# A change to a kernel

A Trainium2 kernel in Tile for eight cores. Each change is traced through the code before it is run; then its result is given, and at the end why.

## The inputs

From the reference program:

~~~python
D_MODEL = 2048
BATCH = 1
SEQ = 256
DEPTH = 1
CHUNK = 64
N_MEM = 256
RET_WIDTH = D_MODEL // 2
RET_HEADS = 8
RET_HEAD_DIM = RET_WIDTH // RET_HEADS
LRU_WIDTH = D_MODEL - RET_WIDTH
LRU_BLOCKS = 8
LRU_BLOCK_DIM = LRU_WIDTH // LRU_BLOCKS
CONV_WIDTH = 4
LRU_C = 8.0
IN_COLS = 4 * RET_WIDTH + 2 * LRU_WIDTH
XATTN_HEADS = 4
XATTN_HEAD_DIM = D_MODEL // XATTN_HEADS
PEER_HEADS = 8
PEER_N_KEYS = 128
PEER_N_EXPERTS = PEER_N_KEYS * PEER_N_KEYS
PEER_QUERY_DIM = 256
PEER_HALF = PEER_QUERY_DIM // 2
PEER_TOPK = 16
PEER_BLOCK = 128
ROPE_BASE = 10000.0
NORM_EPS = 1e-6
GN_EPS = 1e-5
kernel_name = 'hybrid_retention_rglru_peer_layer'
~~~

The reference program's inputs, by name, type and shape, before any split over the cores:

~~~text
x: bfloat16 [1, 256, 2048]
mem: bfloat16 [1, 256, 2048]
mix_norm_g: bfloat16 [1, 2048]
w_in: bfloat16 [1, 2048, 6144]
ret_gn_g: bfloat16 [1, 1024]
conv_w: bfloat16 [1, 4, 1024]
conv_b: bfloat16 [1, 1024]
w_rg: bfloat16 [1, 8, 128, 128]
b_rg: bfloat16 [1, 8, 128]
w_ig: bfloat16 [1, 8, 128, 128]
b_ig: bfloat16 [1, 8, 128]
lru_lambda: bfloat16 [1, 1024]
lru_norm_g: bfloat16 [1, 1024]
w_out: bfloat16 [1, 2048, 2048]
xattn_norm_g: bfloat16 [1, 2048]
mem_norm_g: bfloat16 [1, 2048]
w_xq: bfloat16 [1, 2048, 2048]
w_xk: bfloat16 [1, 2048, 2048]
w_xv: bfloat16 [1, 2048, 2048]
w_xo: bfloat16 [1, 2048, 2048]
ffn_norm_g: bfloat16 [1, 2048]
peer_w_q: bfloat16 [1, 2048, 2048]
peer_sub_keys: bfloat16 [1, 8, 2, 128, 128]
peer_u: bfloat16 [1, 16384, 2048]
peer_v: bfloat16 [1, 16384, 2048]
final_norm_g: bfloat16 [2048]
~~~

## The kernel

This version passes the check below. Parts that the changes do not touch are left out, as marked.

~~~python
import ml_dtypes
import numpy as np
import concourse.bass as bass
from concourse import mybir
from concourse.kernels.custom_comms.operand import DstId, remote_transfer
from concourse.libnrt import PhysicalAddress, get_dma_mask_from_physical, logical_to_physical_core_id
F32 = mybir.dt.float32
BF = mybir.dt.bfloat16
FH = mybir.dt.float16
U32 = mybir.dt.uint32
AF = mybir.ActivationFunctionType
ALU = mybir.AluOpType
AX = mybir.AxisListType
KB = 1024
GROUPS = [list(range(8))]
def dump(nc, name, ap):
    pass
def input_shard_spec():
    s8 = ("core_a", "core_b", "hbm")
    s4 = ("core_a", "core_b")
    return {
        "ret_gn_g": (None, s8),
# ... lines 23 to 48 left out
        same = (i[:, None] // 64) == (i[None, :] // 64)
# ... lines 50 to 68 left out
def kernel(tc, ins, outs):
# ... lines 70 to 76 left out
    V, S, P, T, Y = nc.vector, nc.scalar, nc.gpsimd, nc.tensor, nc.sync
# ... lines 78 to 81 left out
    with (
# ... lines 83 to 85 left out
        tc.psum_pool(name="mm", bufs=4) as mmp,
        tc.psum_pool(name="tp", bufs=2) as tpp,
        tc.psum_pool(name="acc", bufs=2) as accp,
    ):
        def at(shape, dt, name, kb, sub=0):
            return big.tile(shape, dt, name=name, offset=kb * KB + sub)
        def w_(shape, dt, name):
            return wk.tile(shape, dt, name=name)
        def mm(shape, dt=F32):
            return mmp.tile(shape, dt, name="mm")
        def tp(shape, dt=BF):
            return tpp.tile(shape, dt, name="tp")
        def acc(shape, dt=F32):
            return accp.tile(shape, dt, name="acc")
        def loader(eng, tile3, src3, nsplit):
            k = tile3.shape[1] // nsplit
            for i in range(nsplit):
                eng.dma_start(out=tile3[:, i * k:(i + 1) * k, :], in_=src3[:, i * k:(i + 1) * k, :])
        paced = []
        def pace(ins):
            if len(paced) >= 3:
                tc.add_manual_dep(ins.ins if hasattr(ins, "ins") else ins, (paced[-3]).name, mybir.DependencyInfo(
                    mybir.DependencyClass.Sync, mybir.DependencyReason.DATA), reason="pace")
            paced.append(ins.ins if hasattr(ins, "ins") else ins)
        def ploader(tile3, src3, nsplit):
            k = tile3.shape[1] // nsplit
            for i in range(nsplit):
                pace(Y.dma_start(out=tile3[:, i * k:(i + 1) * k, :], in_=src3[:, i * k:(i + 1) * k, :]))
        xT = at([128, 16, 256], BF, "xT", 88)
        mT = at([128, 16, 256], BF, "mT", 96)
        for i in range(2):
            Y.dma_start_transpose(out=xT[:, i * 8:i * 8 + 8, :], in_=ins["x"][0][:, i * 1024:(i + 1) * 1024])
        bfc = w_([128, 448], BF, "bfc")
        S.dma_start(out=bfc[:], in_=d_bfc[:, :])
# ... lines 120 to 124 left out
        def vload(nm, t, r, n, off):
            a = ins[nm]
            if nm in ("conv_w", "b_rg", "b_ig"):
                src = a[0]
            elif nm in ("xattn_norm_g", "ffn_norm_g"):
                src = a[0].rearrange("(p k) -> k p", k=2)
            else:
                src = a[0].rearrange("(k p) -> k p", p=128)
            (S if off == 0 else Y).dma_start(out=t[r:r + n, :], in_=src)
            row_of[nm] = off + r
        vload("mix_norm_g", vec, 0, 16, 0)
        vload("mem_norm_g", vec, 16, 16, 0)
        win = at([128, 16, 6, 128], BF, "win", 0)
        wsrc = ins["w_in"][0].rearrange("(k p) (s h c) -> p k s h c", p=128, s=6, h=8)
        def load_win(s, parts=1):
            n = 16 // parts
            for i in range(parts):
                Y.dma_start(out=win[:, i * n:i * n + n, s, :],
                            in_=wsrc[:, i * n:i * n + n, s, bass.ds(pid_y, 1), :].rearrange("p k o c -> p k (o c)"))
# ... lines 144 to 149 left out
        wrg = at([128, 2, 128], BF, "wrg", 126)
        Y.dma_start(out=wrg[:, 0, :], in_=ins["w_rg"][0, 0])
        Y.dma_start(out=wrg[:, 1, :], in_=ins["w_ig"][0, 0])
        load_win(1)
        cs = at([128, 2, 256], F32, "cs", 120)
        Y.dma_start(out=cs[:], in_=d_cs[:, :, :])
# ... lines 156 to 159 left out
        load_win(2)
        dtab = at([128, 2, 256], F32, "dtab", 122)
        Y.dma_start(out=dtab[:], in_=d_dt[bass.ds(pid_y, 1), :, :, :].rearrange("o p j i -> p (o j) i"))
        for i in range(2):
            Y.dma_start_transpose(out=mT[:, i * 8:i * 8 + 8, :], in_=ins["mem"][0][:, i * 1024:(i + 1) * 1024])
        for s in (5, 3):
            load_win(s)
        xsl = w_([128, 2, 256], BF, "xsl")
        for t in range(2):
            Y.dma_start(out=xsl[:, t, :], in_=ins["x"][0, t * 128:(t + 1) * 128, bass.ds(pid_y * 256, 256)])
        wxk = at([128, 16, 256], BF, "wxk", 104)
        loader(Y, wxk, ins["w_xk"][0].rearrange("(k p) n -> p k n", p=128), 2)
        wout = at([128, 16, 256], BF, "wout", 160)
        loader(Y, wout, ins["w_out"][0].rearrange("(k p) n -> p k n", p=128), 2)
        wxv = at([128, 16, 256], BF, "wxv", 114)
        ploader(wxv, ins["w_xv"][0].rearrange("(k p) n -> p k n", p=128), 8)
        idh = w_([128, 128], FH, "idh")
        Y.dma_start(out=idh[:], in_=d_idh[:, :])
        wxq = at([128, 16, 512], BF, "wxq", 144)
        par_y = pid_y % 2
        wxq4 = wxq[:].rearrange("p (r c) n -> p r c n", c=2)
        xq4 = ins["w_xq"][0].rearrange("(r p c) n -> p r c n", p=128, c=2)
        for i in range(2):
            r4_ = slice(i * 4, i * 4 + 4)
            for c in range(2):
                pace(Y.dma_start(out=wxq4[:, r4_, c, 0:256], in_=xq4[:, r4_, c, bass.ds(par_y * 256, 256)]))
                pace(Y.dma_start(out=wxq4[:, r4_, c, 256:512], in_=xq4[:, r4_, c, bass.ds(256 - par_y * 256, 256)]))
        wxo = at([128, 16, 256], BF, "wxo", 168)
        ploader(wxo, ins["w_xo"][0].rearrange("(k p) n -> p k n", p=128), 4)
        f32c = w_([128, 256], F32, "f32c")
        idf, blk = f32c[:, 0:128], f32c[:, 128:256]
        P.tensor_copy(idf, idb)
        P.tensor_copy(blk, bfc[:, 320:448])
        ones_bf = w_([128, 128], BF, "ones_bf")
        V.memset(ones_bf[:], 1.0)
        ones_f = w_([128, 128], F32, "ones_f")
        V.memset(ones_f[:], 1.0)
        vecT = w_([128, 48], F32, "vecT")
        vtp = tp([128, 32])
        T.transpose(vtp[:], vec[:], idb[0:32, 0:32])
        V.tensor_copy(vecT[:, 0:32], vtp[:])
        def col(nm, k=0):
            c = row_of[nm] + k
            return vecT[:, c:c + 1]
        expo = w_([128, 1], F32, "expo")
        P.memset(expo[:], -0.5)
        rs_n = [0]
        def rsqrt_(dst, src, scale, eps):
            rs_n[0] += 1
            w = w_([128, 2], F32, "rsw%d" % rs_n[0])[:, 0:src.shape[1]]
            V.tensor_scalar(w, src, scale, eps, ALU.mult, ALU.add)
            P.tensor_tensor(dst, w, expo[:, 0:1].to_broadcast([128, src.shape[1]]), ALU.pow)
        def row_bc(colt, dst, kb=186):
            dg = at([128, 2, 128], F32, "dg%s" % colt.name, kb)
            for t in range(2):
                V.tensor_scalar(dg[:, t, :], idf, colt[:, t:t + 1], None, ALU.mult)
            for t in range(2):
                T.matmul(dst[:, t * 128:(t + 1) * 128], ones_f[:], dg[:, t, :], start=True, stop=True)
        last_mm = [None]
        def proj(s, lo=True):
            ps = mm([128, 256])
            for dc in range(16):
                last_mm[0] = T.matmul(ps[:], win[:, dc, s, :], xh[:, dc, :], start=(dc == 0), stop=(not lo and dc == 15))
                if lo:
                    T.matmul(ps[:], win[:, dc, s, :], xl[:, dc, :], start=False, stop=(dc == 15))
            return ps
        def split_pair(xt, hi, lo, sq, gname, tag, first=None, after=None):
            pc = accp.tile([128, 2], F32, name="acc")
            def square(gq):
                g4 = slice(gq * 4, gq * 4 + 4)
                if gq == 3 and tag == "x":
                    S.activation(sq[:, g4, :], xt[:, g4, :], AF.Square)
                else:
                    P.tensor_tensor(sq[:, g4, :], xt[:, g4, :], xt[:, g4, :], ALU.mult)
            def gain(dc):
                c = row_of[gname] + dc
                return vecT[:, c:c + 1]
            def high(dc):
                if dc % 4 < 3 or (tag == "m" and dc < 8):
                    S.activation(hi[:, dc, :], xt[:, dc, :], AF.Copy, scale=gain(dc))
                else:
                    V.tensor_scalar(hi[:, dc, :], xt[:, dc, :], gain(dc), None, ALU.mult)
            def low(dc):
                V.scalar_tensor_tensor(lo[:, dc, :], xt[:, dc, :], gain(dc), hi[:, dc, :], ALU.mult, ALU.subtract)
            for gq in range(4):
                square(gq)
                for dc in range(gq * 4, gq * 4 + 4):
                    if after is not None and gq >= 2:
                        with tc.issue_after(after[0].ins), tc.issue_after(after[1].ins):
                            high(dc)
                            low(dc)
                    else:
                        high(dc)
                        low(dc)
            fst = first() if first else None
            for t in range(2):
                for dc in range(16):
                    T.matmul(pc[:, t:t + 1], sq[:, dc, t * 128:(t + 1) * 128], ones_bf[:, 0:1], start=(dc == 0), stop=(dc == 15))
            rt = w_([128, 2], F32, tag + "_rt")
            rsqrt_(rt[:], pc[:], 1.0 / 2048, 1e-6)
            return rt, fst
        def stat_bc(rt, tag):
            rbp = mm([128, 256])
            row_bc(rt, rbp)
            rbc = at([128, 256], F32, tag + "_rbc", 191) if tag == "x" else w_([128, 256], F32, tag + "_rbc")
            S.copy(rbc[:], rbp[:])
            return rbc
        xh = at([128, 16, 256], FH, "xh", 24)
        xl = at([128, 16, 256], FH, "xl", 32)
        sqx = at([128, 16, 256], BF, "sqx", 184)
        rx_t, xps = split_pair(xT, xh, xl, sqx, "mix_norm_g", "x", lambda: proj(4))
        qps_ = proj(0)
        rx_bc = stat_bc(rx_t, "x")
        vtp2 = tp([128, 16])
        T.transpose(vtp2[:, 0:8], vec2[:], idb[0:8, 0:8])
        V.tensor_copy(vecT[:, 32:40], vtp2[:, 0:8])
        vtp3 = tp([128, 16])
        T.transpose(vtp3[:, 0:6], vec3[:], idb[0:6, 0:6])
        V.tensor_copy(vecT[:, 40:46], vtp3[:, 0:6])
        lam = w_([128, 6], F32, "lam")
        S.activation(lam[:, 0:1], col("lru_lambda"), AF.Abs)
        S.activation(lam[:, 1:2], lam[:, 0:1], AF.Exp, scale=-1.0)
        S.activation(lam[:, 2:3], lam[:, 1:2], AF.Ln, bias=1.0)
        V.tensor_scalar(lam[:, 3:4], col("lru_lambda"), 0.0, None, ALU.min)
# ... lines 284 to 295 left out
        def fw(shape, name, i):
            return at(shape, F32, name, 56 + i if i < 8 else 72 + i)
        def rotary(ps, name, i):
            r_ = fw([128, 256], name, i)
            b_ = fw([128, 256], name + "b", i + 1)
            V.tensor_tensor(r_[:], ps[:], csr[:, 0, :], ALU.mult)
            V.tensor_tensor(b_[0:64, :], ps[64:128, :], csr[64:128, 1, :], ALU.mult)
            V.tensor_tensor(b_[64:128, :], ps[0:64, :], csr[0:64, 1, :], ALU.mult)
            V.tensor_tensor(r_[:], r_[:], b_[:], ALU.add)
            return r_
        xbp = fw([128, 260], "xbp", 12)
        V.memset(xbp[:, 0:4], 0.0)
        V.tensor_tensor(xbp[:, 4:260], xps[:], rx_bc[:], ALU.mult)
        xc = fw([128, 256], "xc", 14)
        V.tensor_scalar(xc[:], xbp[:, 1:257], col("conv_w", 0), col("conv_b"), ALU.mult, ALU.add)
# ... lines 311 to 315 left out
        qr = rotary(qps_, "qr", 0)
        kps = proj(1)
        th = []
        for gi in range(2):
            ps = mm([128, 256])
            T.matmul(ps[:], wrg[:, gi, :], xcp[:, 0, :], start=True, stop=False)
            T.matmul(ps[:], wrg[:, gi, :], xcp[:, 1, :], start=False, stop=True)
            t_ = fw([128, 256], "th%d" % gi, 10 + gi)
            S.activation(t_[:], ps[:], AF.Tanh, bias=hb[:, gi:gi + 1], scale=0.5)
            th.append(t_)
        t2 = fw([128, 256], "t2", 8)
        S.activation(t2[:], th[0][:], AF.Tanh, bias=c2, scale=c2)
        aa = fw([128, 256], "aa", 9)
        S.activation(aa[:], th[0][:], AF.Exp, bias=c2, scale=c2)
        den = fw([128, 256], "den", 12)
        S.activation(den[:], aa[:], AF.Square)
        V.scalar_tensor_tensor(t2[:], den[:], 1.0, t2[:], ALU.add, ALU.mult)
        kr = rotary(kps, "kr", 2)
        S.activation(t2[:], t2[:], AF.Sqrt, scale=-1.0)
        V.scalar_tensor_tensor(xc[:], th[1][:], 1.0, xc[:], ALU.add, ALU.mult)
        V.scalar_tensor_tensor(xc[:], t2[:], 0.5, xc[:], ALU.mult, ALU.mult)
        hs = fw([128, 256], "hs", 10)
        V.tensor_tensor_scan(hs[:], aa[:], xc[:], 0.0, ALU.mult, ALU.add)
        vps = mm([128, 2, 128])
        for t in range(2):
            for dc in range(16):
                T.matmul(vps[:, t, :], xh[:, dc, t * 128:(t + 1) * 128], win[:, dc, 2, :], start=(dc == 0), stop=False)
                T.matmul(vps[:, t, :], xl[:, dc, t * 128:(t + 1) * 128], win[:, dc, 2, :], start=False, stop=(dc == 15))
        sps = mm([128, 2, 256])
        T.matmul(sps[:, 0, :], kr[:, 0:128], qr[:], start=True, stop=True)
        T.matmul(sps[:, 1, 128:256], kr[:, 128:256], qr[:, 128:256], start=True, stop=True)
        sd = fw([128, 2, 256], "sd", 4)
        V.tensor_tensor(sd[:, 0, :], sps[:, 0, :], dtab[:, 0, :], ALU.mult)
        V.tensor_tensor(sd[:, 1, 128:256], sps[:, 1, 128:256], dtab[:, 1, 128:256], ALU.mult)
        vc = fw([128, 2, 128], "vc", 6)
        vsum = w_([128, 2], F32, "vsum")
        for t in range(2):
            S.activation(vc[:, t, :], vps[:, t, :], AF.Copy, scale=rx_t[:, t:t + 1], accum_out=vsum[:, t:t + 1])
        V.tensor_scalar(vsum[:], vsum[:], -1.0 / 128, None, ALU.mult)
        for t in range(2):
            V.tensor_scalar(vc[:, t, :], vc[:, t, :], vsum[:, t:t + 1], None, ALU.add)
        yps = proj(5, False)
        gps = proj(3, False)
        ops = acc([128, 256])
        with tc.issue_after(last_mm[0].ins):
            T.matmul(ops[:], vc[:, 0, :], sd[:, 0, :], start=True, stop=False)
            T.matmul(ops[:, 128:256], vc[:, 1, :], sd[:, 1, 128:256], start=False, stop=True)
        osq = fw([128, 256], "osq", 0)
        osq_i = S.activation(osq[:], ops[:], AF.Square)
        vr = mm([128, 2])
        for t in range(2):
            T.matmul(vr[:, t:t + 1], osq[:, t * 128:(t + 1) * 128], ones_f[:, 0:1], start=True, stop=True)
        rg = w_([128, 2], F32, "rg")
        rsqrt_(rg[:], vr[:], 1.0 / 128, 1e-5)
        rgp = mm([128, 256])
        row_bc(rg, rgp)
        yb = fw([128, 256], "yb", 11)
        V.tensor_tensor(yb[:], yps[:], rx_bc[:], ALU.mult)
        y2 = fw([128, 256], "y2", 7)
        S.activation(y2[:], yb[:], AF.Square)
        V.tensor_scalar(y2[:], y2[:], 0.044715, 1.0, ALU.mult, ALU.add)
        V.tensor_tensor(y2[:], y2[:], yb[:], ALU.mult)
        with tc.issue_after(osq_i.ins):
            S.activation(y2[:], y2[:], AF.Tanh, scale=0.7978845608028654)
        V.scalar_tensor_tensor(yb[:], y2[:], 1.0, yb[:], ALU.add, ALU.mult)
        V.scalar_tensor_tensor(hs[:], hs[:], 0.5, yb[:], ALU.mult, ALU.mult)
        dump(nc, "ylru", hs[:])
        ysq = at([128, 256], BF, "ysq", 188)
# ... lines 384 to 388 left out
        def tok_sum(sqs, tile2, nt=2):
            pr = mm([128, nt])
            for t in range(nt):
                for k, sq in enumerate(sqs):
                    T.matmul(pr[:, t:t + 1], sq[:, t * 128:(t + 1) * 128], ones_bf[:, 0:1], start=(k == 0), stop=(k == len(sqs) - 1))
            V.tensor_copy(tile2, pr[:])
        row1 = w_([128, 2], F32, "row1")
# ... lines 396 to 398 left out
        gth = fw([128, 256], "gth", 3)
        S.activation(gth[:], gx[:], AF.Tanh, scale=0.5)
        V.scalar_tensor_tensor(gx[:], gth[:], 1.0, gx[:], ALU.add, ALU.mult)
        grs = fw([128, 256], "grs", 9)
        S.copy(grs[:], rgp[:])
        V.tensor_tensor(grs[:], ops[:], grs[:], ALU.mult)
        V.scalar_tensor_tensor(grs[:], grs[:], gng[:], gx[:], ALU.mult, ALU.mult)
        cret = at([128, 2, 256], BF, "cret", 184)
        cret0 = S.copy(cret[:, 0, :], grs[:])
        last_ret = V.tensor_tensor(cret[:, 1, :], grs[:], cret[:, 0, :], ALU.subtract)
        def allgather(dst, src, pat):
            with tc.collective(replica_groups=GROUPS, shared_outs=[dst], sems=1) as cc:
                (recv,) = cc.sems
                inc = cc.remote_dma_broadcast_einops(dst, src, remote_sem=recv, repeat=pat)
                cc.wait_inc(recv, inc, acquire=[dst])
        def alltoall(dst, src, pat, sizes=None):
            with tc.collective(replica_groups=GROUPS, shared_outs=[dst], sems=1) as cc:
                (recv,) = cc.sems
                inc = cc.remote_dma_broadcast_einops(dst, src, remote_sem=recv, rearrange=pat, sizes=sizes)
                cc.wait_inc(recv, inc, acquire=[dst])
        def exchange(items):
            with tc.collective(replica_groups=GROUPS, shared_outs=[it[0] for it in items], sems=len(items)) as cc:
                incs = []
                for sem, (dst, src, kind, pat) in zip(cc.sems, items):
                    incs.append(cc.remote_dma_broadcast_einops(dst, src, remote_sem=sem, **{kind: pat}))
                for sem, inc, it in zip(cc.sems, incs, items):
                    cc.wait_inc(sem, inc, acquire=[it[0]])
        gret = at([128, 8, 2, 256], BF, "gret", 64)
        glru = at([128, 8, 2, 256], BF, "glru", 72)
        grow1 = w_([128, 8, 2], F32, "grow1")
        exchange([
            (glru[:].rearrange("p r a b -> p r (a b)"), clru[:].rearrange("p a b -> p (a b)"), "repeat", "R p f -> S p R f"),
            (grow1[:], row1[:], "repeat", "R p f -> S p R f"),
            (gret[:].rearrange("p r a b -> p r (a b)"), cret[:].rearrange("p a b -> p (a b)"), "repeat", "R p f -> S p R f"),
        ])
        mh = at([128, 16, 256], FH, "mh", 40)
        ml = at([128, 16, 256], FH, "ml", 48)
        sqm = at([128, 16, 256], BF, "sqm", 176)
        rm_t, _ = split_pair(mT, mh, ml, sqm, "mem_norm_g", "m", after=(cret0, last_ret))
        wpq = at([128, 16, 256], BF, "wpq", 176)
        ploader(wpq[:].rearrange("p (r c) n -> p r c n", c=2), ins["peer_w_q"][0].rearrange("(r p c) n -> p r c n", p=128, c=2), 4)
        knat = w_([128, 2, 128], BF, "knat")
        Y.dma_start(out=knat[:], in_=ins["peer_sub_keys"][0, 0].rearrange("c k d -> k c d"))
        gf = w_([128, 512], BF, "gf")
        for db in range(4):
            Y.dma_start(out=gf[32 * db:32 * db + 32, :], in_=ins["final_norm_g"][db * 512:(db + 1) * 512].partition_broadcast(32))
        keysT = w_([128, 2, 128], BF, "keysT")
        ktp = tp([128, 2, 128])
        for c in range(2):
            T.transpose(ktp[:, c, :], knat[:, c, :], idb)
        V.tensor_copy(keysT[:], ktp[:])
        woc = wout[:].rearrange("p k (m c) -> p k c m", c=2)
        xsc = xsl[:].rearrange("p t (m c) -> p t c m", c=2)
        psr, psl = acc([128, 2, 256]), acc([128, 2, 256])
        for ct in range(2):
            for R in range(8):
                for hl in range(2):
                    T.matmul(psl[:, ct, :], woc[:, 8 + R, ct, :], glru[:, R, hl, :], start=(R == 0 and hl == 0), stop=(R == 7 and hl == 1))
        gsum = w_([128, 2], F32, "gsum")
        V.reduce_sum(gsum[:], grow1[:].rearrange("p r t -> p t r"), axis=AX.X)
        rlt = w_([128, 2], F32, "rlt")
        rsqrt_(rlt[:], gsum[:], 1.0 / 1024, 1e-6)
        rlp = mm([128, 256])
        row_bc(rlt, rlp)
        rlb = at([128, 256], F32, "rlb", 58)
        S.copy(rlb[:], rlp[:])
# ... lines 465 to 468 left out
        for ct in range(2):
            for R in range(8):
                for hl in range(2):
                    T.matmul(psr[:, ct, :], woc[:, R, ct, :], gret[:, R, hl, :], start=(R == 0 and hl == 0), stop=False)
            for t in range(2):
                last_wo = T.matmul(psr[:, ct, t * 128:(t + 1) * 128], xsc[:, t, ct, :], idb, start=False, stop=(t == 1))
            V.tensor_tensor(h1[:, ct, :], h1[:, ct, :], psr[:, ct, :], ALU.add)
            h1v = h1[:, ct, :].rearrange("p (h t) -> p h t", h=2)
            S.activation(src2[:, 0:2, ct, 0, :], h1v, AF.Copy, scale=col("xattn_norm_g", ct))
            V.scalar_tensor_tensor(src2[:, 0:2, ct, 1, :], h1v, col("xattn_norm_g", ct), src2[:, 0:2, ct, 0, :], ALU.mult, ALU.subtract)
            V.tensor_copy(src2[:, 2:4, ct], src2[:, 0:2, ct])
# ... lines 480 to 482 left out
        row2 = w_([128, 4, 2], F32, "row2")
        rp2 = mm([128, 2])
        for t in range(2):
            for ct in range(2):
                T.matmul(rp2[:, t:t + 1], hsq[:, ct, t * 128:(t + 1) * 128], ones_bf[:, 0:1], start=(ct == 0), stop=(ct == 1))
        V.tensor_copy(row2[:], rp2[:].unsqueeze(1).to_broadcast([128, 4, 2]))
        g2 = at([128, 8, 2, 2, 128], BF, "g2", 80)
        grow2 = w_([128, 8, 1], F32, "grow2")
        exchange([
            (g2[:].rearrange("p r a b t -> p r (a b t)"), src2[:].rearrange("p s a b t -> p s (a b t)"), "rearrange", "R p S f -> S p R f"),
            (grow2[:], row2[:].rearrange("p a (h f) -> p (a h) f", f=1), "rearrange", "R p S f -> S p R f"),
        ])
        kvx = at([128, 2, 1536], BF, "kvx", 120)
        for jc in range(2):
            ps = tp([128, 256], F32)
            for dc in range(16):
                lw = wxk[:, dc, jc * 128:(jc + 1) * 128]
                T.matmul(ps[:], lw, mh[:, dc, :], start=(dc == 0), stop=False)
                T.matmul(ps[:], lw, ml[:, dc, :], start=False, stop=(dc == 15))
            if jc == 0:
                rm_bc = stat_bc(rm_t, "m")
            kf = at([128, 256], F32, "kf%d" % jc, 56 + jc % 2)
            V.tensor_tensor(kf[:], ps[:], rm_bc[:], ALU.mult)
            k0 = kvx[:, 0, jc * 512:jc * 512 + 256]
            S.copy(k0, kf[:])
            V.tensor_tensor(kvx[:, 0, jc * 512 + 256:jc * 512 + 512], kf[:], k0, ALU.subtract)
        for t in range(2):
            ps = tp([128, 256], F32)
            for dc in range(16):
                T.matmul(ps[:], mh[:, dc, t * 128:(t + 1) * 128], wxv[:, dc, :], start=(dc == 0), stop=(dc == 15))
            S.activation(kvx[:, 0, 1024 + t * 256:1280 + t * 256].bitcast(FH), ps[:], AF.Copy, scale=rm_t[:, t:t + 1])
        with tc.collective(replica_groups=GROUPS, shared_outs=[kvx[:, 1, :]], sems=2) as cc:
            passed = cc.remote_sem_update_broadcast(cc.sems[1]).ins
            for arm in tc.SwitchCoreId([mybir.EngineType.Pool], n=128):
                rank = arm.logical % 8
                peer = logical_to_physical_core_id(arm.logical - rank + (rank ^ 1), 0, trn_type="TRN2")
                pa = PhysicalAddress.from_phys(peer)
                cc.remote_dma_fused([remote_transfer(
                    dst_ids=[DstId(rid=pa.rid, pnc=pa.pnc)], dma_engine_mask=get_dma_mask_from_physical(arm.pa.phys, peer),
                    remote_sem=cc.sems[0].sem, src=kvx[:, 0, :], dst=kvx[:, 1, :])])
            cc.wait_inc(cc.sems[0], 16, acquire=[kvx[:, 1, :]])
            cc.wait_inc(cc.sems[1], passed.remote_sem_inc(), acquire=[kvx[:, 1, :]])
        def kx(jc, hl):
            return kvx[:, jc // 2, (jc % 2) * 512 + hl * 256:(jc % 2) * 512 + hl * 256 + 256]
        def vx(jc, t):
            o = 1024 + t * 256 + (jc % 2) * 128
            return kvx[:, jc // 2, o:o + 128].bitcast(FH)
        qps = acc([128, 4, 128])
        for jc in range(4):
            for k in range(16):
                for hl in range(2):
                    T.matmul(qps[:, jc, :], wxq[:, k, jc * 128:(jc + 1) * 128], g2[:, k // 2, k % 2, hl, :],
                             start=(k == 0 and hl == 0), stop=(k == 15 and hl == 1))
        qpair = at([128, 4, 2, 128], BF, "qpair", 106)
        S.copy(qpair[:, :, 0, :], qps[:])
# ... lines 538 to 540 left out
        r2 = w_([128, 1], F32, "r2")
        rsqrt_(r2[:], ss2[:], 1.0 / 2048, 1e-6)
        V.tensor_scalar(r2[:], r2[:], 512.0**-0.5, None, ALU.mult)
        scp = mm([128, 256])
        for jc in range(4):
            T.matmul(scp[:], qpair[:, jc, 0, :], kx(jc, 0), start=(jc == 0), stop=False)
            T.matmul(scp[:], qpair[:, jc, 0, :], kx(jc, 1), start=False, stop=False)
            last_sc = T.matmul(scp[:], qpair[:, jc, 1, :], kx(jc, 0), start=False, stop=(jc == 3))
        sm = w_([128, 4], F32, "sm")
        V.reduce_max(sm[:, 0:1], scp[:], axis=AX.X)
        V.scalar_tensor_tensor(sm[:, 1:2], sm[:, 0:1], -1.0, r2[:], ALU.mult, ALU.mult)
        pe_ = at([128, 256], F32, "pe_", 108)
        S.activation(pe_[:], scp[:], AF.Exp, bias=sm[:, 1:2], scale=r2[:], accum_out=sm[:, 2:3])
        V.reciprocal(sm[:, 3:4], sm[:, 2:3])
        p16 = at([128, 256], FH, "p16", 110)
        V.tensor_scalar(p16[:], pe_[:], sm[:, 3:4], None, ALU.mult)
        ptp = mm([128, 2, 128], FH)
        for c in range(2):
            T.transpose(ptp[:, c, :], p16[:, c * 128:(c + 1) * 128], idh[:])
        pT = at([128, 2, 128], FH, "pT", 110, 512)
        V.tensor_copy(pT[:], ptp[:])
        ops2 = mm([128, 4, 128])
        for jc in range(4):
            for c in range(2):
                last_o = T.matmul(ops2[:, jc, :], vx(jc, c), pT[:, c, :], start=(c == 0), stop=(c == 1))
        o16 = at([128, 512], FH, "o16", 109)
        S.copy(o16[:, bass.ds(par_s * 256, 256)], ops2[:, 0:2, :].rearrange("p a b -> p (a b)"))
        V.tensor_copy(o16[:, bass.ds(256 - par_v * 256, 256)], ops2[:, 2:4, :].rearrange("p a b -> p (a b)"))
        og = at([128, 8, 512], FH, "og", 96)
        allgather(og[:], o16[:], "R p f -> S p R f")
        wxc = wxo[:].rearrange("p k (m c) -> p k c m", c=2)
        psw = acc([128, 2, 256])
        for ct in range(2):
            for j in range(16):
                hh, jc = j // 4, j % 4
                last_xo = T.matmul(psw[:, ct, :], wxc[:, j, ct, :], og[:, 2 * hh:2 * hh + 2, jc * 128:(jc + 1) * 128],
                         start=(j == 0), stop=(j == 15))
        h2 = w_([128, 2, 256], F32, "h2")
        V.tensor_tensor(h2[:], psw[:], h1[:], ALU.add)
        dump(nc, "h2", h2[:])
        src4 = at([128, 2, 256], FH, "src4", 160)
        for ct in range(2):
            V.tensor_scalar(src4[:, ct, :], h2[:, ct, :], g3s[:, ct:ct + 1], None, ALU.mult)
# ... lines 584 to 586 left out
        tok_sum([hsq2[:, 0, :], hsq2[:, 1, :]], row3[:])
        xr = at([128, 8, 2, 256], FH, "xr", 184)
        grow3 = w_([128, 8, 2], F32, "grow3")
        exchange([
# ... lines 591 to 598 left out
        for t in range(2):
            hp = mm([128, 2, 128])
            for ct in range(2):
                T.transpose(hp[:, ct, :], h2p[:, ct, t], idf)
            V.tensor_copy(hpad[:, t, bass.ds(pid_v * 256, 256)].rearrange("p (m c) -> p m c", c=2), hp[:].rearrange("p c m -> p m c"))
        pqs = acc([128, 2, 256])
        for c in range(2):
            for k in range(16):
                last_pq = T.matmul(pqs[:, c, :], wpq[:, k, c * 128:(c + 1) * 128], xr[:, k // 2, k % 2, :], start=(k == 0), stop=(k == 15))
        pq = at([128, 2, 256], FH, "pq", 163)
        S.copy(pq[:, 0, :], pqs[:, 0, :])
        V.tensor_copy(pq[:, 1, :], pqs[:, 1, :])
        g3sum = w_([128, 2], F32, "g3sum")
        V.reduce_sum(g3sum[:], grow3[:].rearrange("p r t -> p t r"), axis=AX.X)
        r3t = w_([128, 2], F32, "r3t")
        rsqrt_(r3t[:], g3sum[:], 1.0 / 2048, 1e-6)
        V.tensor_scalar(r3t[:], r3t[:], 16.0, None, ALU.mult)
        r3p = mm([128, 256])
        row_bc(r3t, r3p, 167)
        r3h = at([128, 256], FH, "r3h", 165)
        S.copy(r3h[:], r3p[:])
        xs = at([128, 16, 256], FH, "xs", 144)
        for gq in range(4):
            (P if gq == 3 else V).tensor_tensor(xs[:, gq * 4:gq * 4 + 4, :], xr[:, gq * 2:gq * 2 + 2].rearrange("p r a t -> p (r a) t"),
                            r3h[:].unsqueeze(1).to_broadcast([128, 4, 256]), ALU.mult)
        pss = acc([128, 2, 2, 128])
        for t in range(2):
            for c in range(2):
                T.matmul(pss[:, t, c, :], pq[:, c, t * 128:(t + 1) * 128], keysT[:, c, :], start=True, stop=True)
        uT = []
        def u_chunk(ec):
            us = big.tile([128, 2048], BF, name="us%d" % ec, offset=(136, 140, 64, 68, 72, 76, 88, 92)[ec % 8] * KB)
            for i in range(2):
                pace(Y.dma_start(out=us[:, i * 1024:(i + 1) * 1024], in_=ins["peer_u"][0, ec * 128:(ec + 1) * 128, i * 1024:(i + 1) * 1024]))
            ut = at([128, 8, 128, 2], BF, "uT%d" % ec, 4 * ec)
            us32, ut32 = us[:].bitcast(F32), ut[:].rearrange("p r e c -> p (r e c)").bitcast(F32)
            for half in range(2):
                ps = tp([128, 4, 128], F32)
                for k in range(4):
                    T.transpose(ps[:, k, :], us32[:, (half * 4 + k) * 128:(half * 4 + k + 1) * 128], idf)
                dst, src_ = ut32[:, half * 512:half * 512 + 512], ps[:].rearrange("p a b -> p (a b)")
                if (2 * ec + half) % 3 == 0:
                    V.tensor_copy(dst, src_)
                else:
                    S.copy(dst, src_)
            uT.append(ut)
        for lo_, hi_, after in ((0, 2, last_sc), (2, 7, last_o), (7, 12, last_xo), (12, 16, last_pq)):
            with tc.issue_after(after.ins):
                for ec in range(lo_, hi_):
                    u_chunk(ec)
        vsb = []
        for db in range(4):
            vt = at([128, 16, 512], BF, "v%d" % db, 64 + 16 * db)
            with tc.issue_after(paced[-1]):
                ploader(vt, ins["peer_v"][0].rearrange("(k p) n -> p k n", p=128)[:, :, db * 512:(db + 1) * 512], 8)
            vsb.append(vt)
        v1 = w_([128, 2, 2, 16], F32, "v1")
        ix = w_([128, 2, 2, 16], U32, "ix")
        ct_ = w_([128, 2, 16], F32, "ct_")
        cp = w_([128, 2, 16], U32, "cp")
        NEG = -1e30
# ... lines 660 to 705 left out
        for t in range(2):
            p5 = mm([16, 3, 128])
            for v in range(3):
                T.transpose(p5[:, v, :], vals[:, t, v, :], idf)
# ... lines 710 to 719 left out
        for t8 in range(4):
# ... lines 721 to 726 left out
            for hf in range(2):
                ps = mm([128, 4, 128])
                for tt in range(4):
                    last_w = T.matmul(ps[:, tt, :], ob[:, :, hf * 4 + tt], oa[:, :, hf * 4 + tt], start=True, stop=True)
                t4 = t8 * 2 + hf
                S.copy(wsv[:, t4 * 4:t4 * 4 + 4, :], ps[:])
# ... lines 733 to 735 left out
        def u_pair(k2):
            ps = acc([128, 2, 256])
            for kk in range(2):
                for dc in range(16):
                    T.matmul(ps[:, kk, :], uT[2 * k2 + kk][:, dc // 2, :, dc % 2], xs[:, dc, :], start=(dc == 0), stop=(dc == 15))
            S.activation(act[:, 2 * k2:2 * k2 + 2, :], ps[:], AF.Gelu_apprx_tanh)
# ... lines 742 to 757 left out
        def reduce_part(db):
            q = slice(32 * db, 32 * db + 32)
            for t in range(2):
                T.matmul(psf[q, :], sel[:, 32 * t:32 * t + 32], r7s[db, t][:], start=(t == 0), stop=(t == 1))
            S.activation(fsq[q, :], psf[q, :], AF.Square, accum_out=fss[q, 0:1])
            V.tensor_tensor(yo[q, :], psf[q, :], gf[q, :], ALU.mult)
# ... lines 764 to 799 left out
~~~

## The check

Each version is built for the chip and then run in the instruction-level simulator with its race detector on. The run must end, and the outputs must be finite and agree with the reference within bounds. A version can fail by a data race, a semaphore race, a deadlock, NaN or inf, wrong values, a read of memory that it has not written, or a refusal by the build. The simulator fills memory that was never written with NaN and refuses most reads of bytes that still belong to an earlier tile. Tile gives a tile its slot at its first write; tiles of one tag take their slots in the order in which the code first writes them, while other ready work may be reordered; a deadlock over slots is found when the kernel is built. The race detector takes semaphore waits and drains, with what follows from them, as order. Queue order serves between TensorE's matmuls and transposes, except in the row-tile case below; on another engine it does not order a compute instruction's write after an earlier compute instruction's read, whatever the distance. It also counts as data races, when nothing orders them, two engines on one PSUM bank and 32-partition quadrant, reads included; two matmuls from different row tiles of one tiling mode into one bank and quadrant; and two Pool instructions in which different Q7 cores both read or both write the same 16 partitions, the cores being counted from each operand's start partition. A wait on an engine's compute instruction covers its earlier compute instructions. Most reads of SBUF or PSUM bytes last written under another tensor's name are refused, padding included.

## Change 1, to the kernel above

~~~diff
--- before.py
+++ after.py
@@ -169,10 +169,10 @@
             Y.dma_start(out=xsl[:, t, :], in_=ins["x"][0, t * 128:(t + 1) * 128, bass.ds(pid_y * 256, 256)])
         wxk = at([128, 16, 256], BF, "wxk", 104)
         loader(Y, wxk, ins["w_xk"][0].rearrange("(k p) n -> p k n", p=128), 2)
+        wxv = at([128, 16, 256], BF, "wxv", 112)
+        loader(Y, wxv, ins["w_xv"][0].rearrange("(k p) n -> p k n", p=128), 2)
         wout = at([128, 16, 256], BF, "wout", 160)
-        loader(Y, wout, ins["w_out"][0].rearrange("(k p) n -> p k n", p=128), 2)
-        wxv = at([128, 16, 256], BF, "wxv", 114)
-        ploader(wxv, ins["w_xv"][0].rearrange("(k p) n -> p k n", p=128), 8)
+        ploader(wout, ins["w_out"][0].rearrange("(k p) n -> p k n", p=128), 4)
         idh = w_([128, 128], FH, "idh")
         Y.dma_start(out=idh[:], in_=d_idh[:, :])
         wxq = at([128, 16, 512], BF, "wxq", 144)
@@ -184,6 +184,13 @@
             for c in range(2):
                 pace(Y.dma_start(out=wxq4[:, r4_, c, 0:256], in_=xq4[:, r4_, c, bass.ds(par_y * 256, 256)]))
                 pace(Y.dma_start(out=wxq4[:, r4_, c, 256:512], in_=xq4[:, r4_, c, bass.ds(256 - par_y * 256, 256)]))
+        us_ = {}
+        def u_load(ec):
+            us_[ec] = big.tile([128, 2048], BF, name="us%d" % ec, offset=(136, 140, 64, 68, 72, 76, 88, 92)[ec % 8] * KB)
+            for i in range(2):
+                pace(Y.dma_start(out=us_[ec][:, i * 1024:(i + 1) * 1024], in_=ins["peer_u"][0, ec * 128:(ec + 1) * 128, i * 1024:(i + 1) * 1024]))
+        for ec in range(2):
+            u_load(ec)
         wxo = at([128, 16, 256], BF, "wxo", 168)
         ploader(wxo, ins["w_xo"][0].rearrange("(k p) n -> p k n", p=128), 4)
         f32c = w_([128, 256], F32, "f32c")
@@ -223,8 +230,7 @@
                 if lo:
                     T.matmul(ps[:], win[:, dc, s, :], xl[:, dc, :], start=False, stop=(dc == 15))
             return ps
-        def split_pair(xt, hi, lo, sq, gname, tag, first=None, after=None):
-            pc = accp.tile([128, 2], F32, name="acc")
+        def splitter(xt, hi, lo, sq, gname, tag):
             def square(gq):
                 g4 = slice(gq * 4, gq * 4 + 4)
                 if gq == 3 and tag == "x":
@@ -235,29 +241,21 @@
                 c = row_of[gname] + dc
                 return vecT[:, c:c + 1]
             def high(dc):
-                if dc % 4 < 3 or (tag == "m" and dc < 8):
+                if dc % 4 < 3 or (tag == "m" and dc < 12):
                     S.activation(hi[:, dc, :], xt[:, dc, :], AF.Copy, scale=gain(dc))
                 else:
                     V.tensor_scalar(hi[:, dc, :], xt[:, dc, :], gain(dc), None, ALU.mult)
             def low(dc):
                 V.scalar_tensor_tensor(lo[:, dc, :], xt[:, dc, :], gain(dc), hi[:, dc, :], ALU.mult, ALU.subtract)
-            for gq in range(4):
-                square(gq)
-                for dc in range(gq * 4, gq * 4 + 4):
-                    if after is not None and gq >= 2:
-                        with tc.issue_after(after[0].ins), tc.issue_after(after[1].ins):
-                            high(dc)
-                            low(dc)
-                    else:
-                        high(dc)
-                        low(dc)
-            fst = first() if first else None
-            for t in range(2):
-                for dc in range(16):
-                    T.matmul(pc[:, t:t + 1], sq[:, dc, t * 128:(t + 1) * 128], ones_bf[:, 0:1], start=(dc == 0), stop=(dc == 15))
-            rt = w_([128, 2], F32, tag + "_rt")
-            rsqrt_(rt[:], pc[:], 1.0 / 2048, 1e-6)
-            return rt, fst
+            def stat():
+                pc = accp.tile([128, 2], F32, name="acc")
+                for t in range(2):
+                    for dc in range(16):
+                        T.matmul(pc[:, t:t + 1], sq[:, dc, t * 128:(t + 1) * 128], ones_bf[:, 0:1], start=(dc == 0), stop=(dc == 15))
+                rt = w_([128, 2], F32, tag + "_rt")
+                rsqrt_(rt[:], pc[:], 1.0 / 2048, 1e-6)
+                return rt
+            return square, high, low, stat
         def stat_bc(rt, tag):
             rbp = mm([128, 256])
             row_bc(rt, rbp)
@@ -267,7 +265,14 @@
         xh = at([128, 16, 256], FH, "xh", 24)
         xl = at([128, 16, 256], FH, "xl", 32)
         sqx = at([128, 16, 256], BF, "sqx", 184)
-        rx_t, xps = split_pair(xT, xh, xl, sqx, "mix_norm_g", "x", lambda: proj(4))
+        square, high, low, stat = splitter(xT, xh, xl, sqx, "mix_norm_g", "x")
+        for gq in range(4):
+            square(gq)
+            for dc in range(gq * 4, gq * 4 + 4):
+                high(dc)
+                low(dc)
+        xps = proj(4)
+        rx_t = stat()
         qps_ = proj(0)
         rx_bc = stat_bc(rx_t, "x")
         vtp2 = tp([128, 16])
@@ -354,21 +359,45 @@
         V.tensor_scalar(vsum[:], vsum[:], -1.0 / 128, None, ALU.mult)
         for t in range(2):
             V.tensor_scalar(vc[:, t, :], vc[:, t, :], vsum[:, t:t + 1], None, ALU.add)
+        mh = at([128, 16, 256], FH, "mh", 40)
+        ml = at([128, 16, 256], FH, "ml", 48)
+        sqm = at([128, 16, 256], BF, "sqm", 176)
+        m_square, m_high, m_low, m_stat = splitter(mT, mh, ml, sqm, "mem_norm_g", "m")
+        for gq in range(4):
+            m_square(gq)
+            for dc in range(gq * 4, gq * 4 + 4):
+                if dc < 12:
+                    m_high(dc)
+                if dc < 8:
+                    m_low(dc)
+        kp = [tp([128, 256], F32), tp([128, 256], F32)]
+        def k_part(jc, lo_, hi_):
+            for dc in range(lo_, hi_):
+                lw = wxk[:, dc, jc * 128:(jc + 1) * 128]
+                T.matmul(kp[jc][:], lw, mh[:, dc, :], start=(dc == 0), stop=False)
+                last = T.matmul(kp[jc][:], lw, ml[:, dc, :], start=False, stop=(dc == 15))
+            return last
         yps = proj(5, False)
         gps = proj(3, False)
         ops = acc([128, 256])
         with tc.issue_after(last_mm[0].ins):
             T.matmul(ops[:], vc[:, 0, :], sd[:, 0, :], start=True, stop=False)
-            T.matmul(ops[:, 128:256], vc[:, 1, :], sd[:, 1, 128:256], start=False, stop=True)
+            o_last = T.matmul(ops[:, 128:256], vc[:, 1, :], sd[:, 1, 128:256], start=False, stop=True)
+        with tc.issue_after(o_last.ins):
+            k_last = k_part(0, 0, 8)
         osq = fw([128, 256], "osq", 0)
         osq_i = S.activation(osq[:], ops[:], AF.Square)
         vr = mm([128, 2])
-        for t in range(2):
-            T.matmul(vr[:, t:t + 1], osq[:, t * 128:(t + 1) * 128], ones_f[:, 0:1], start=True, stop=True)
+        with tc.issue_after(k_last.ins):
+            for t in range(2):
+                vr_last = T.matmul(vr[:, t:t + 1], osq[:, t * 128:(t + 1) * 128], ones_f[:, 0:1], start=True, stop=True)
+        with tc.issue_after(vr_last.ins):
+            k_last = k_part(1, 0, 8)
         rg = w_([128, 2], F32, "rg")
         rsqrt_(rg[:], vr[:], 1.0 / 128, 1e-5)
         rgp = mm([128, 256])
-        row_bc(rg, rgp)
+        with tc.issue_after(k_last.ins):
+            row_bc(rg, rgp)
         yb = fw([128, 256], "yb", 11)
         V.tensor_tensor(yb[:], yps[:], rx_bc[:], ALU.mult)
         y2 = fw([128, 256], "y2", 7)
@@ -431,10 +460,11 @@
             (grow1[:], row1[:], "repeat", "R p f -> S p R f"),
             (gret[:].rearrange("p r a b -> p r (a b)"), cret[:].rearrange("p a b -> p (a b)"), "repeat", "R p f -> S p R f"),
         ])
-        mh = at([128, 16, 256], FH, "mh", 40)
-        ml = at([128, 16, 256], FH, "ml", 48)
-        sqm = at([128, 16, 256], BF, "sqm", 176)
-        rm_t, _ = split_pair(mT, mh, ml, sqm, "mem_norm_g", "m", after=(cret0, last_ret))
+        for dc in range(8, 16):
+            with tc.issue_after(cret0.ins), tc.issue_after(last_ret.ins):
+                if dc >= 12:
+                    m_high(dc)
+                m_low(dc)
         wpq = at([128, 16, 256], BF, "wpq", 176)
         ploader(wpq[:].rearrange("p (r c) n -> p r c n", c=2), ins["peer_w_q"][0].rearrange("(r p c) n -> p r c n", p=128, c=2), 4)
         knat = w_([128, 2, 128], BF, "knat")
@@ -443,10 +473,19 @@
         for db in range(4):
             Y.dma_start(out=gf[32 * db:32 * db + 32, :], in_=ins["final_norm_g"][db * 512:(db + 1) * 512].partition_broadcast(32))
         keysT = w_([128, 2, 128], BF, "keysT")
-        ktp = tp([128, 2, 128])
+        ktp = mm([128, 2, 128], BF)
         for c in range(2):
             T.transpose(ktp[:, c, :], knat[:, c, :], idb)
         V.tensor_copy(keysT[:], ktp[:])
+        rm_t = m_stat()
+        rm_bc = stat_bc(rm_t, "m")
+        kvx = at([128, 2, 1536], BF, "kvx", 120)
+        vm = mm([128, 2, 256])
+        for t in range(2):
+            for dc in range(16):
+                T.matmul(vm[:, t, :], mh[:, dc, t * 128:(t + 1) * 128], wxv[:, dc, :], start=(dc == 0), stop=(dc == 15))
+            S.activation(kvx[:, 0, 1024 + t * 256:1280 + t * 256].bitcast(FH), vm[:, t, :], AF.Copy, scale=rm_t[:, t:t + 1])
+        k_part(0, 8, 16)
         woc = wout[:].rearrange("p k (m c) -> p k c m", c=2)
         xsc = xsl[:].rearrange("p t (m c) -> p t c m", c=2)
         psr, psl = acc([128, 2, 256]), acc([128, 2, 256])
@@ -492,25 +531,14 @@
             (g2[:].rearrange("p r a b t -> p r (a b t)"), src2[:].rearrange("p s a b t -> p s (a b t)"), "rearrange", "R p S f -> S p R f"),
             (grow2[:], row2[:].rearrange("p a (h f) -> p (a h) f", f=1), "rearrange", "R p S f -> S p R f"),
         ])
-        kvx = at([128, 2, 1536], BF, "kvx", 120)
         for jc in range(2):
-            ps = tp([128, 256], F32)
-            for dc in range(16):
-                lw = wxk[:, dc, jc * 128:(jc + 1) * 128]
-                T.matmul(ps[:], lw, mh[:, dc, :], start=(dc == 0), stop=False)
-                T.matmul(ps[:], lw, ml[:, dc, :], start=False, stop=(dc == 15))
-            if jc == 0:
-                rm_bc = stat_bc(rm_t, "m")
+            if jc == 1:
+                k_part(1, 8, 16)
             kf = at([128, 256], F32, "kf%d" % jc, 56 + jc % 2)
-            V.tensor_tensor(kf[:], ps[:], rm_bc[:], ALU.mult)
+            V.tensor_tensor(kf[:], kp[jc][:], rm_bc[:], ALU.mult)
             k0 = kvx[:, 0, jc * 512:jc * 512 + 256]
             S.copy(k0, kf[:])
             V.tensor_tensor(kvx[:, 0, jc * 512 + 256:jc * 512 + 512], kf[:], k0, ALU.subtract)
-        for t in range(2):
-            ps = tp([128, 256], F32)
-            for dc in range(16):
-                T.matmul(ps[:], mh[:, dc, t * 128:(t + 1) * 128], wxv[:, dc, :], start=(dc == 0), stop=(dc == 15))
-            S.activation(kvx[:, 0, 1024 + t * 256:1280 + t * 256].bitcast(FH), ps[:], AF.Copy, scale=rm_t[:, t:t + 1])
         with tc.collective(replica_groups=GROUPS, shared_outs=[kvx[:, 1, :]], sems=2) as cc:
             passed = cc.remote_sem_update_broadcast(cc.sems[1]).ins
             for arm in tc.SwitchCoreId([mybir.EngineType.Pool], n=128):
@@ -627,9 +655,9 @@
                 T.matmul(pss[:, t, c, :], pq[:, c, t * 128:(t + 1) * 128], keysT[:, c, :], start=True, stop=True)
         uT = []
         def u_chunk(ec):
-            us = big.tile([128, 2048], BF, name="us%d" % ec, offset=(136, 140, 64, 68, 72, 76, 88, 92)[ec % 8] * KB)
-            for i in range(2):
-                pace(Y.dma_start(out=us[:, i * 1024:(i + 1) * 1024], in_=ins["peer_u"][0, ec * 128:(ec + 1) * 128, i * 1024:(i + 1) * 1024]))
+            if ec not in us_:
+                u_load(ec)
+            us = us_[ec]
             ut = at([128, 8, 128, 2], BF, "uT%d" % ec, 4 * ec)
             us32, ut32 = us[:].bitcast(F32), ut[:].rearrange("p r e c -> p (r e c)").bitcast(F32)
             for half in range(2):
@@ -642,7 +670,7 @@
                 else:
                     S.copy(dst, src_)
             uT.append(ut)
-        for lo_, hi_, after in ((0, 2, last_sc), (2, 7, last_o), (7, 12, last_xo), (12, 16, last_pq)):
+        for lo_, hi_, after in ((0, 2, last_wo), (2, 7, last_o), (7, 12, last_xo), (12, 16, last_pq)):
             with tc.issue_after(after.ins):
                 for ec in range(lo_, hi_):
                     u_chunk(ec)
~~~

### Trace

1. The hunks in order.
 - (a) `wxv` moves from 114 to 112 KiB and loads unpaced. `wout` becomes paced, in four parts.
 - (b) `us0` and `us1` (136, 140 KiB) load early, on the pace chain.
 - (c) `split_pair` becomes `splitter`, returning closures. For "m", `high` runs on ScalarE for dc below 12.
 - (d) The x side calls the closures in line.
 - (e) `mh`, `ml`, `sqm` and the first m work move before `yps`. `kp` holds both `tp` slots, and half of K is interleaved with the retention matmuls.
 - (f) The rest of the m split stays after exchange 1.
 - (g) `ktp` moves to tag `mm`. `m_stat`, `stat_bc` and V (tile `vm`) now stand before the output projection, and `kvx` is first written there.
 - (h) The old K and V loops shrink.
 - (i) `u_chunk` uses the preloaded tiles, and its first pair is held by `last_wo`.

2. Does `wxv` fit? 16*256*2 = 8192 B, so it covers 112 to 120. `wxk` covers 104 to 112, `cs` 120 to 122 and `kvx` 120 to 126 (2*1536*2 = 6144 B). The new range touches none of them. The old range, 114 to 122, overlapped both `cs` and `kvx`. That matters for (g): the `vm` t=0 activation writes `kvx` before the t=1 matmuls read `wxv`, and with the old offset the write would wait for a release that needs t=1. At 112 that cycle is absent. Printed tiles at 112 to 114 are only the late `v3`. `csr`, `xcp`, `h1` and `src2` are placed on lines left out, so their offsets cannot be checked.

3. `wpq` (176 to 184) is loaded in the code before `rm_t = m_stat()`, which reads `sqm` in the same bytes. Does the load overwrite `sqm`? A tile's release depends on all its accessors, the `m_stat` matmuls included, and `wpq` gets its space at its first write, after that release. The passing code relies on this: `wxv` at 114 was loaded in code before `cs`, at 120, could be folded with `rx_bc` into `csr`. So the DMA waits.

4. Can that wait become a cycle? `m_stat` needs the four Pool squares, `ones_bf` and an `acc` slot. The `acc` order of first writes is `pc` of x, `ops`, `pc` of m, `psl`, `psr`. The x `pc` is free after its `rsqrt_`, so m's `pc` does not wait for `wpq`. `knat` follows `wpq` in the code but is unpaced and has its own tile, so it is ready work that may go ahead. Later paced loads only follow `wpq`. No edge returns to `m_stat`.

5. The `tp` tag has two slots. `vtp`, `vtp2` and `vtp3` are copied out early. Then `kp[0]` and `kp[1]` take both slots until the `kf` multiplies. `ktp` would have needed a third, and it is now `mm([128, 2, 128], BF)`, a transpose output matching BF `knat`, 512 B. The next users are the `u_chunk` transposes. They wait for `kf0` and `kf1`, which need `k_part(0, 8, 16)`, `k_part(1, 8, 16)` and `rm_bc`, all earlier in the code and independent of `u_chunk`.

6. The `mm` tag has four slots. From (e) the order is `yps`, `gps`, `vr`, `rgp`, the row1 sum, `ktp`, the m broadcast, `vm`, `rlp`, `rp2`. `yps` is freed by `yb`, and `vr` by `rsqrt_`. `rgp` is freed by `S.copy(grs[:], rgp[:])`. `vm` is freed by two activations needing only `rm_t`. Each release depends on earlier or independent work.

7. TensorE ordering edges run: last proj, `ops`, K0 half, `vr`, K1 half, `row_bc(rg)`. K0 half needs `mh` and `ml` 0 to 7, made from `mT` without reading `ops`. `osq` needs `ops` only. The tanh held by `osq_i` is on ScalarE. The chain has no loop.

8. Accumulation: `k_part(0, 0, 8)` gives dc=0 `start=True` and ends on dc=7 with `stop=False`. The second call runs dc 8 to 15 and stops on the `ml` product of 15. Foreign `start=True` matmuls run in between. The Trainium skill's page on PSUM says such a matmul clears bits over its own 2 KiB bank and written quadrants. Each `kp` tile is padded to its own bank and stays live, so its bits survive. K1 is the same.

9. `vm` holds two groups in one bank, 2*256*4 = 2048 B. Could ScalarE read t=0 while TensorE writes t=1? The PSUM page calls that a collision. Tile serializes same-bank pairs of two engines within one tensor, so the t=1 matmuls wait for the first activation. Clearing the bits leaves the t=0 data anyway.

10. Coverage of the m split. High: dc 0 to 11 early, 12 to 15 late. Low: 0 to 7 early, 8 to 15 late. Every dc is written once. `m_low(8)` reads `mh` 8, written early. `vm` reads all sixteen `mh` slices after the late loop, and the second K halves read `ml` 8 to 15 likewise. Squares cover gq 0 to 3 on Pool, all from partition 0.

11. `kvx`: V fills 1024 to 1535, two 256-element pieces, and K fills 0 to 1023 as 512 per jc. All are written before the pair exchange sends `kvx[:, 0, :]`. Local work never writes `kvx[:, 1, :]`, and the exchange with its acquire is unchanged. `dtab` at 122 to 124 must be released first. Its readers are the `sd` multiplies, which do not need `kvx`.

12. `us0` and `us1`: 2048*2 = 4096 B each, 136 to 144, ending where `wxq` starts. Held until the transposes after `last_wo`, they could block an unseen tile there. Among printed tiles nothing between collides. `last_wo` needs both psr groups, not `u_chunk`. `uT0` and `uT1` at 0 to 8 wait for `win`, whose last readers are the projections. `u_chunk(2)` onward finds no entry and calls `u_load` as before.

13. Pacing: the new order is `wout` 4, `wxq` 8, `us` 4, `wxo` 4, `wpq` 4. Each depends on the DMA three back. `wout`, `wxq` and `wxo` have printed space to themselves early. The total remains a forward chain.

14. Each is released by its two matmuls before the next needs the bytes. `cret` at 184 to 185 is clear of them.

15. Forecast: no failure follows from the printed lines. The riskiest access is the `wpq` load over `sqm` before its reader in code. It closes because release waits for every accessor and `m_stat` needs nothing from `wpq`. The residual risk is a slot cycle with a tile on a left-out line, at 112 to 114, 120 to 126 or 136 to 144. That would appear as a deadlock in the build. A pass is the more likely result.

Verdict before the run: it passes the check (chance of passing: 68 in 100).

### Result

The version passed the check.

## Why change 1 passed

A near version deadlocked:

~~~text
concourse.bass_interp.DeadlockException: Deadlock detected!
Tile kvx_763 (needed by I-934, InstTensorCopy from kernel.py::540) is waiting for a slot of tag 'offset=122880 bytes=6144 bufs=1 align_bytes=32' of pool 'big' (bufs=1); live tiles on the bytes of that tag's free slots: wxv_161.
Tile hpad_1327 (needed by I-1328, InstMemset from kernel.py::623) is waiting for a slot of tag 'offset=172032 bytes=8192 bufs=1 align_bytes=32' of pool 'big' (bufs=1); all of that tag's slots are held by wxo_186.
[cut]
~~~

From that version to this one:

~~~diff
--- before.py
+++ after.py
@@ -170,5 +170,5 @@
         wxk = at([128, 16, 256], BF, "wxk", 104)
         loader(Y, wxk, ins["w_xk"][0].rearrange("(k p) n -> p k n", p=128), 2)
-        wxv = at([128, 16, 256], BF, "wxv", 114)
+        wxv = at([128, 16, 256], BF, "wxv", 112)
         loader(Y, wxv, ins["w_xv"][0].rearrange("(k p) n -> p k n", p=128), 2)
         wout = at([128, 16, 256], BF, "wout", 160)
~~~

The easiest place to break was the new V loop. It fills both halves of one `vm` tile, and its first activation writes `kvx` before the `t=1` matmuls read `wxv`. `kvx` sits at 120 KiB (offset 122880, 6144 bytes). Tile gives a tile its slot at its first write, and overlapping bytes must first be released by every reader of the earlier tile.

With `wxv` at 114 KiB, its 8192 bytes ran to 122 KiB and covered the first 2 KiB of `kvx`. The near version's message shows exactly that: `kvx_763`, needed by `I-934`, waits while `wxv_161` is live on its bytes. Likely the loop closes inside the V code: the `kvx` write waits for the `t=1` readers of `wxv`, and those wait for the `t=0` activation, because Tile serializes two engines on one bank within a tensor. The message prints only the slot wait. Counted from the hunk headers, line 540 is `S.copy(k0, kf[:])` of the K loop, another write of `kvx` that waits for the same slot, so the message does not name the V activation. The `hpad_1327` line looks like a later consequence.

At 112 KiB, `wxv` ends at 122880, exactly where `kvx` starts, so no byte is shared and the cycle has no edge. The kernel before change 1 kept 114 safely: each V pass there used its own `tp` tile, in a slot that a `kf` multiply frees, so the reads of `wxv` waited for no write of `kvx`. The slot rule comes from the check's text and the message.

On a chip. No chip run of this version is shown, and a pass in the simulator leaves that open.

The trace in hindsight. The forecast was right. Step 2 decided it: 8192 B from 112 ends at 120, and it names the cycle that 114 would make, whose slot wait the near version then showed. Step 9 supplies the same-bank serialization behind that cycle. The pass also settles, for this build, the slot doubts of steps 3 to 7 and step 15's remaining doubt about tiles on left-out lines at 112 to 114, 120 to 126 or 136 to 144.

Recounted: 2*16*256 = 8192, 2*1536*2 = 6144, 2*256*4 = 2048, and 4096 for each `us` tile. Step 6 says too little: the `vm` activations need not only `rm_t` but also the bytes of `kvx`, which is the wait that steps 2 and 11 treat. Step 3's account of `cs` folded into `csr`, and the clearances in steps 2, 12 and 13, lean on left-out lines.

To carry over. When a change moves the first write of a fixed-offset tile ahead of later reads of another tile, compare the byte ranges of the two, and check whether those reads wait for that write through a shared PSUM bank.
